# A change to a kernel

A Trainium2 kernel in raw Bass. Each change is traced through the code before it is run; then its result is given, and at the end why.

## The inputs

From the reference program:

~~~python
D_MODEL = 1024
BATCH = 1
SEQ = 256
DEPTH = 2
GRID_W = 64
CTX_LEN = 256
BRANCH_WIDTH = D_MODEL // 2
N_BRANCH = 3
HEAD_DIM = 64
NA_HEADS = BRANCH_WIDTH // HEAD_DIM
NA_KH_MAX = 8
NA_KW = 16
ROPE_THETA = 10000.0
NEG_INF = -1e30
POOL_WINDOWS = (2, 4, 8, 16)
POOL_GROUPS = len(POOL_WINDOWS)
POOL_GROUP_DIM = BRANCH_WIDTH // POOL_GROUPS
HY_ORDER = 2
HY_SHORT = 3
HY_EMB_DIM = 33
HY_FILTER_HIDDEN = 64
HY_MIN_DECAY = math.log(1e-2) / 0.3
HY_MAX_DECAY = math.log(1e-2) / 1.5
N_EXPERTS = 16
N_GROUPS = 4
EXPERTS_PER_GROUP = N_EXPERTS // N_GROUPS
TOP_K = 2
EXPERT_FF = D_MODEL // 2
N_MOD = 6
RMS_EPS = 1e-6
POOL_OFF = 3 * BRANCH_WIDTH
HY_OFF = POOL_OFF + BRANCH_WIDTH
GATE_OFF = HY_OFF + (HY_ORDER + 1) * BRANCH_WIDTH
IN_WIDTH = GATE_OFF + N_BRANCH * D_MODEL
kernel_name = 'hybrid_natten_pool_hyena_moe_dit'
~~~

The reference program's inputs, by name, type and shape:

~~~text
x: float32 [1, 256, 1024]
c: float32 [1, 1024]
ctx: float32 [1, 256, 1024]
c_ctx: float32 [1024]
norm1_g: float32 [2, 1024]
norm2_g: float32 [2, 1024]
w_mod: float32 [2, 1024, 6144]
b_mod: float32 [2, 6144]
w_in: float32 [2, 1024, 6656]
rpb: float32 [2, 8, 15, 31]
pool_w: float32 [2, 4, 128, 128]
pool_scale: float32 [2, 512]
hy_short_w: float32 [2, 3, 1536]
hy_short_b: float32 [2, 1536]
hy_w1: float32 [2, 33, 64]
hy_b1: float32 [2, 64]
hy_freq: float32 [2, 64]
hy_w2: float32 [2, 64, 64]
hy_b2: float32 [2, 64]
hy_w3: float32 [2, 64, 2048]
hy_skip: float32 [2, 2, 512]
w_branch: float32 [2, 3, 512, 1024]
w_out: float32 [2, 1024, 1024]
w_router: float32 [1024, 16]
router_bias: float32 [16]
w_gate_e: float32 [2, 16, 1024, 512]
w_up_e: float32 [2, 16, 1024, 512]
w_down_e: float32 [2, 16, 512, 1024]
final_g: float32 [1024]
~~~

## The kernel

This version passes the check below. Parts that the changes do not touch are left out, as marked.

~~~python
from contextlib import ExitStack
import concourse.bass as bass
from concourse import mybir
P = 128
D = 1024
DK = D // P
SEQ = 256
CTX = 256
NT = SEQ + CTX
DEPTH = 2
BW = D // 2
BK = BW // P
# ... lines 13 to 20 left out
MOD_T = N_MOD * DK
# ... lines 22 to 34 left out
RS = 3
RW = 2048
WS = 4
AHEAD = 2
MOD_C = 24
IN_C = 14
MERGE_C = 18
OUT_C = 4
# ... lines 43 to 47 left out
HALVES = 2 * (IN_C + 2 * MERGE_C // 3 + OUT_C)
C_G1, C_G2, C_BMOD = 0, 8, 16
C_PS = C_BMOD + MOD_T
C_TAP = C_PS + BK
# ... lines 52 to 54 left out
C_N = C_FILT + 3
IN_ORDER = [8, 9, 10, 11, 12, 13, 6, 7, 0, 1, 2, 3, 4, 5]
# ... lines 57 to 62 stand in the diff
TWO_PI = 6.283185307179586
def build(nc, a, out):
    ctx = ExitStack()
    with ctx:
        def sb(name, shape, dt=F32):
            return ctx.enter_context(nc.sbuf_tensor(name, shape, dt))
        def sem(name):
            return ctx.enter_context(nc.semaphore(name))
        def sems(name, n=DEPTH):
            return [sem(f"{name}{i}") for i in range(n)]
        def both(name):
            return [sem(name)] * DEPTH
        def tcols(l):
            return NT if l == 0 else SEQ
        def streams(l):
            return 2 if l == 0 else 1
# ... lines 79 to 83 left out
        ring_r = nc.alloc_sbuf_tensor_at("ring_parts", [P, RS, RW], F32R, offset=ring_at)
# ... lines 85 to 98 left out
        ident, perm, tri, ones = (square[:, i, :] for i in range(4))
# ... lines 100 to 120 left out
        def area(o, n):
            assert o + n <= MIX
            return mix[:, o:o + n]
        ys = area(0, 6144).rearrange("p (n c t) -> p n c t", n=3, c=BK)
        qT = ys[:, 0]
        ys_pool = ys[:, 1]
# ... lines 127 to 132 left out
        ys_hi = [mix_r[:, 10240:10240 + 12 * t].rearrange("p (n c t) -> p n c t", n=3, c=BK) for t in (NT, SEQ)]
        ys_lo = mix_r[:, 0:6144].rearrange("p (n c t) -> p n c t", n=3, c=BK)
        wb_hi = mix_r[:, 20480:22528]
        ctx_in, ctx_hi, ctx_lo = (v[:, :, SEQ:NT] for v in (xT, h_hi, h_lo))
        def in_context(l, at):
            return l == 1 and order[at][0] == "merge" and order[at][2] % 6 == 4
        mg_hi = [mix_r[:, 10240:10240 + 8 * t].rearrange("p (k t) -> p k t", k=DK) for t in (NT, SEQ)]
        mg_lo = mix_r[:, 0:4096].rearrange("p (k t) -> p k t", k=DK)
        merged = area(6144, 4096).rearrange("p (k t) -> p k t", k=DK)
# ... lines 142 to 148 stand in the diff
        def by_layer(name, n, rows=P):
            return [area(p[name], n)[0:rows] for p in places]
# ... lines 151 to 160 left out
        mrow = work[:, 3072:4096].rearrange("p (i c) -> p i c", i=2)
# ... lines 162 to 173 left out
        rtmp = area(16384, 512).rearrange("p (i t) -> p i t", i=2)
        rope = area(16896, 512).rearrange("p (i t) -> p i t", i=2)
# ... lines 176 to 181 left out
        gate_t = work[:, 0:1024].rearrange("p (i t) -> p i t", i=2)
# ... lines 183 to 191 left out
        share2 = area(5504, 16).rearrange("p (b x) -> p b x", x=2)
        share = area(5568, 8)
# ... lines 194 to 199 stand in the diff
        cnt_u, over_idx = counts[:, 0:1], counts[:, 1:2]
        wsel = sb("wsel", [P, 2, 4])
# ... lines 202 to 234 left out
        bank = [ctx.enter_context(nc.psum_tensor(f"bank{i}", [P, 512], F32)) for i in range(8)]
# ... lines 236 to 240 left out
        ring_used = sem("ring_used")
        w_h = sem("weight_half_leading")
        w_l = sem("weight_half_split")
        w_u = sem("weight_half_used")
# ... lines 245 to 253 left out
        m_ev = both("mod_rows_copied")
# ... lines 255 to 265 left out
        j_pe = sems("proj_products")
        j_c = both("conv_centre")
        j_d = sems("proj_taken_dve")
        j_a = both("proj_taken_act")
        pw_pe = both("pool_products")
        pw_a = both("pool_scaled")
# ... lines 272 to 292 left out
        g_yl = sem("branch_in_split")
        g_wc = sem("branch_weights_beside_ring")
        g_wh = sem("branch_weights_leading")
        g_wl = sem("branch_weights_split")
        g_pe = sems("merge_products")
        g_t = both("gate_tanh")
# ... lines 299 to 358 left out
        def mbank(i):
            return bank[5 + i % 2]
# ... lines 361 to 381 left out
        def merge_chunk(m):
            n, r = divmod(m, DK)
            return 6 * n + 3 * (r // 4) + 2 * (r % 4 // 2)
        order = [("mod", 0, k) for k in range(DK)]
        for l in range(DEPTH):
            order.append(("in", l, 0))
            for g in range(2 * IN_C - AHEAD):
                if g % 2 == 0:
# ... lines 390 to 405 stand in the diff
            n = (4, 8)[l]
            return i if s == 0 else n + (s - 1) * (n + n // 2) + i
# ... lines 408 to 411 left out
        def expert_chunk(l):
            pieces = {}
# ... lines 414 to 425 left out
        def full_at(idx):
            return 16 * (idx // RS + 1)
# ... lines 428 to 430 left out
        def _(sp):
# ... lines 432 to 449 left out
            def expert_load(l, c):
# ... lines 451 to 477 left out
                src = a[name][l, e].rearrange("(p k) n -> p (k n)", p=P)[:, h * 2048:(h + 1) * 2048]
                sp.dma_start(raw(l, c), src).then_inc(x_full[piece_sem(l, c)], 16)
            def filter_tables(l):
                if l == 0:
                    sp.dma_start(cc[:, 0, :], a["c_cols"]).then_inc(s_ldf[l], 16)
                    sp.dma_start(par[0][:], a["par0"]).then_inc(s_ldf[l], 16)
                for dst, src in ((fz[l], a["filter_in"]), (fw1[l], a["hy_w1"][l]), (fw2[l], a["hy_w2"][l])):
                    sp.dma_start(dst, src).then_inc(s_ldf[l], 16)
                if l == 0:
                    sp.dma_start(square[:], a["square"]).then_inc(s_ld, 16)
                    sp.dma_start(xT[:], a["x_cols"]).then_inc(s_ld, 16)
# ... lines 489 to 501 left out
            def mod_piece(p):
                if p:
                    sp.wait_ge(m_us, p)
                else:
# ... lines 506 to 513 stand in the diff
                for at in range(lo, before_experts[l]):
                    kind, ll, i = order[at]
                    if at == lo and l == 0:
                        filter_tables(l)
                    if at == lo + RS * (1 - l):
                        filter_transforms(l)
                    if at == at_of[("in", l, 1)]:
                        tables(l)
                    if kind == "mod":
                        k = 1
                        src = a["w_mod"][ll, i % DK * P:(i % DK + 1) * P, i // DK * RW:(i // DK + 1) * RW]
                        src = src.rearrange("p (k n) -> p k n", k=1)
                    else:
                        src, k = chunk_src(l, i + {"in": 0, "merge": IN_C, "out": IN_C + MERGE_C}[kind])
                    if kind == "merge" and in_context(l, at):
                        sp.wait_ge(ring_full[at % RS], full_at(at - RS))
                        if i < 6:
                            sp.wait_ge(n_x, 3 * DK)
                        else:
                            sp.wait_ge(ring_used, direct_to[at - 6])
                        for x in range(2):
                            sp.dma_start(ctx_in[:, 4 * x:4 * x + 4], src[:, :, x * SEQ:(x + 1) * SEQ]).then_inc(g_wc, 16)
                        sp.nop().then_inc(ring_full[at % RS], 16)
# ... lines 537 to 549 stand in the diff
                most = sp.value_load(cnt_u[0:1, 0:1], min_val=0, max_val=NT)
                sp.wait_ge(x_hd[l], 16 * l + 1)
                with sp.If(most > CAP[l]):
                    X = CAP[0] // CAP[l]
                    with sp.Fori(0, tcols(l) // CAP[l] - 1) as r:
                        with sp.Fori(0, E_N // X) as q:
# ... lines 556 to 573 left out
        def _(pool):
            for l in range(DEPTH):
                T = tcols(l)
                nt = T // P
                def trail(q, slot, x, raw):
                    pool.wait_ge(w_h, q + 1)
# ... lines 580 to 591 stand in the diff
                        pool.wait_ge(y_z[l], 2 * streams(l) * BK)
# ... lines 593 to 601 stand in the diff
                for m in range(AHEAD, DK):
                    trail(q0 + m0 + 3 * DK + m, m % WS, m % 2, at_of[("out", l, m // 2)] % RS)
# ... lines 604 to 610 left out
                def gather(e, dst, done):
                    pool.indirect_dma_start(
                        out=dst, out_offset=None, in_=h_rows[l][0:tcols(l), :],
                        in_offset=bass.IndirectOffsetOnAxis(ap=e, axis=0)).then_inc(done, 16)
# ... lines 615 to 671 left out
                with pool.Else():
                    if l == 0:
                        pool.nop().then_inc(z_r, 1)
# ... lines 675 to 677 left out
            for k in range(GAINS):
                pool.wait_ge(z_x[DEPTH - 1], 16 * (DEPTH - 1) + 2 * (k + 1))
                pool.tensor_scalar(gained[:, k, :], xT[:, k, 0:SEQ], fin_g[:, k:k + 1], None, ALU.mult).then_inc(n_x, 1)
        @block.tensor
        def _(pe):
            mm = nc.tensor.matmul
# ... lines 684 to 688 left out
            def norm_sum_added(inst, cols):
                pe.wait_ge(n_ad, inst // 2 + 1)
                mm(norm_bank(inst)[:, 0:cols], ones, nrm[:, 1, 0:cols], start=True, stop=True).then_inc(n_mm, 1)
            def mm3(dst, stat, mov, start, stop):
                first = mm(dst, stat[0], mov[0], start=start, stop=False)
                mm(dst, stat[1], mov[0], start=False, stop=False)
                return first, mm(dst, stat[0], mov[1], start=False, stop=stop)
# ... lines 696 to 702 stand in the diff
                if i == 2 and k == 0:
                    pe.wait_ge(m_tk[l], 3 * l + 1)
                if l:
                    pe.wait_ge(s_lds, transforms_to(0) + 16 * (DK * i + k + 1))
                    w = mod_next
                else:
                    at = at_of[("mod", l, DK * i + k)]
                    pe.wait_ge(ring_full[at % RS], full_at(at))
                    w = ring[:, at % RS]
                for c in range(4):
                    last = mm(mbank(i)[32 * c:32 * c + 32, :], csil[:, k, :], w[:, c * 512:(c + 1) * 512],
                              start=k == 0, stop=k == DK - 1)
                last.then_inc(m_us if l else ring_used, 1)
            def filter_in(l, i):
                if i == 0:
                    pe.wait_ge(s_ldf[l], 16 * (8 if l else 5))
                    mm(bank[2][0:HY_H, 0:SEQ], fw1[l], fz[l], start=True, stop=True).then_inc(f_p[l], 1)
                else:
                    pe.wait_ge(f_a[l], 6 * l + 1)
                    mm(bank[3][0:HY_H, 0:SEQ], fw2[l], fhid[l][1], start=True, stop=True).then_inc(f_p[l], 1)
# ... lines 723 to 777 left out
            for l in range(DEPTH):
                T = tcols(l)
                S = streams(l)
                q0 = l * HALVES
                def w_part(slot, k):
                    return w_hi[:, slot, k, :], w_lo[:, slot, k, :]
                def h_part(k, c0, c1):
                    return h_hi[:, k, c0:c1], h_lo[:, k, c0:c1]
                if l:
                    for k in range(DK):
# ... lines 788 to 805 stand in the diff
                        first, last = mm3(bank[6 + j % 2][:, 0:256].rearrange("p (x n) -> p x n", x=2),
# ... lines 807 to 823 stand in the diff
                        pe.wait_ge(f_d[l], 10 * l + 10)
                    elif g >= 2:
# ... lines 826 to 828 left out
                    proj_tile(g)
                    if g == 1:
                        spectra_a(l, 1)
                    elif g == 2:
                        spectra_b(l, 1)
                    if l == 0 and g in MOD_AFTER:
                        i, k = divmod(2 * MOD_AFTER[g], DK)
                        for h in range(2):
                            mod(l, 1 + i, k + h)
# ... lines 838 to 844 stand in the diff
                       ).then_inc(pw_pe[l], 1)
                pe.wait_ge(pw_a[l], 4 * l + BK)
                n = 0
                for o in range(HY_O):
                    for s in range(S):
# ... lines 850 to 852 left out
                        for j in range(2):
# ... lines 854 to 866 stand in the diff
                                for f in range(2):
                                    last = mm(bank[4 + c // 2][:, c % 2 * SEQ + i * P:c % 2 * SEQ + (i + 1) * P],
# ... lines 869 to 878 stand in the diff
                        if u >= 2:
# ... lines 880 to 888 stand in the diff
                def scores(v):
# ... lines 890 to 894 left out
                    if s == 0:
                        for h, rows in enumerate(halves):
                            mm(b[h][:, 0:SEQ], qrot[rows, c, x * P:(x + 1) * P], krot[rows, c, :], start=True, stop=True)
                    for h, rows in enumerate(halves):
                        mm(b[h][:, SEQ:NT] if s == 0 else b[h][:, 0:SEQ], qT[rows, c, s * SEQ + x * P:s * SEQ + (x + 1) * P],
                           kT[rows, c, SEQ:NT], start=True, stop=True).then_inc(a_sc[l], 1)
# ... lines 901 to 923 left out
                for v in range(U + 1):
                    if v + 2 < U:
                        scores(v + 2)
                    if v < U:
# ... lines 928 to 975 stand in the diff
                    if m >= 2:
# ... lines 977 to 979 left out
                    for k in range(DK):
                        if m == 0:
                            pe.wait_ge(h_l, 2 * DK * l + DK + k + 1)
                        first, last = mm3(bank[m % 2][:, 0:T], w_part(m % WS, k), (mg_hi[l][:, k, 0:T], mg_lo[:, k, 0:T]),
                                          k == 0, k == DK - 1)
                        if k == 0 and m:
                            first.then_inc(w_u, 1)
# ... lines 987 to 993 stand in the diff
                norm_sum_added(2 * l + 1, T)
                nt = T // P
                pe.wait_ge(q_io[l], 32 * (l + 1))
                for k in range(DK):
# ... lines 998 to 1000 left out
                    last = mm(bank[7][0:E_N, 0:T], wrt[:, k, :], hTs[2 * l + 1][:, k, 0:T], start=k == 0, stop=k == DK - 1)
# ... lines 1002 to 1275 left out
        def _(act):
# ... lines 1277 to 1312 left out
            def lead_h(inst, k):
                act.wait_ge(n_h, inst * DK + k + 1)
                act.wait_ge(n_c[0], inst * DK + k + 1)
                A(h_hi[:, k, :], hTs[inst][:, k, :], ACT.Copy).then_inc(h_h, 1)
# ... lines 1317 to 1319 left out
            def mod_rows(l, i):
                if l:
# ... lines 1322 to 1328 stand in the diff
                    act.wait_ge(m_co[l], 3 * l + 1)
                A(mrow[:, i % 2, :], mbank(i)[:, :], ACT.Copy).then_inc(m_ev[l], 1)
# ... lines 1331 to 1333 left out
            def spectrum_a(l, o):
                act.wait_ge(f_p[l], 8 * l + 4 + 3 * o)
                A(spec[:, o, 0, :], bank[2][:, :], ACT.Copy)
                A(spec[:, o, 1, :], bank[3][:, :], ACT.Copy).then_inc(f_a[l], 1)
            def spectrum_b(l, o):
                act.wait_ge(f_p[l], 8 * l + 5 + 3 * o)
                A(spec[:, o, 2, :], bank[2][:, :], ACT.Copy).then_inc(act_c, 1)
                A(spec[:, o, 3, :], bank[3][:, :], ACT.Copy)
                act.wait_ge(act_c, 2 * l + o + 1)
                A(spec[0:1, o, 2, :], bank[4][0:1, :], ACT.Copy).then_inc(f_a[l], 1)
            act.wait_ge(s_ldf[0], 16 * 5)
            A(cc[:, 1, :], cc[:, 0, :], ACT.Exp, scale=-1.0).then_inc(s_c, 1)
# ... lines 1346 to 1355 left out
            for l in range(DEPTH):
                T = tcols(l)
                S = streams(l)
                pc = par[l]
                q0 = l * HALVES
                def lead(q, slot, x, raw, full):
                    act.wait_ge(ring_full[raw], full)
                    if not isinstance(q, int) or q >= WS:
                        act.wait_ge(w_u, q - (WS - 1))
                    A(w_hi[:, slot], rview(raw, 8)[:, :, x * P:(x + 1) * P], ACT.Copy).then_inc(w_h, 1)
                def lead_in(q):
                    at = half_at(l, q)
                    lead(q0 + q, q % WS, q % 2, at % RS, full_at(at))
# ... lines 1369 to 1376 left out
                for g in range(12):
                    lead_in(g + AHEAD)
                    act.wait_ge(j_pe[l], g + 1)
# ... lines 1380 to 1382 left out
                    A(dst, bank[g % 2][:, 0:T], ACT.Identity, scale=pc[:, C_TAP + 12 + g:C_TAP + 13 + g],
                      bias=pc[:, C_SB + g:C_SB + g + 1]).then_inc(j_c[l], 1)
                    if g == 1:
                        spectrum_a(l, 1)
                    elif g == 2:
                        spectrum_b(l, 1)
                    if l == 0 and g in (7, 11):
                        mod_rows(l, g // 7 if g == 7 else 2)
                for g in range(12, 16):
                    lead_in(g + AHEAD)
                for c in range(BK):
                    act.wait_ge(pw_pe[l], 4 * l + c + 1)
                    A(ys_pool[:, c, 0:T], bank[c][:, 0:T], ACT.Copy, scale=pc[:, C_PS + c:C_PS + c + 1]
                      ).then_inc(pw_a[l], 1)
                done = [16]
                def take_tiles(n):
# ... lines 1399 to 1413 stand in the diff
                    done[0] += n
                for n in range(2 * S):
                    if n:
                        act.wait_ge(y_f[l], 16 * l + 4 * n)
# ... lines 1418 to 1424 stand in the diff
                    w = NT if units[v][2] == 0 else SEQ
                    for h in range(2):
# ... lines 1427 to 1440 left out
                def attended(v):
# ... lines 1442 to 1444 left out
                    A(qT[:, c, col:col + P], bank[6 + v % 2][:, 0:P], ACT.Copy).then_inc(a_o[l], 1)
# ... lines 1446 to 1460 left out
                def branch_in(n, h):
                    at = at_of[("merge", l, 6 * n + 3 * h + 1)]
                    if l and h:
                        act.wait_ge(g_wc, 32 * (n + 1))
                    else:
                        act.wait_ge(ring_full[at % RS], full_at(at))
                    if l == 0 and n + h:
                        act.wait_ge(g_pe[l], 2 * DK * n + 8 * h - 1)
                    elif l and n:
                        act.wait_ge(g_pe[l], 2 * DK * (n - 1) + 8 * h + 7)
                    if l and h:
                        A(ctx_hi, ctx_in, ACT.Copy).then_inc(g_wh, 1)
                    else:
                        A(wb_hi, ring[:, at % RS], ACT.Copy).then_inc(g_wh, 1)
# ... lines 1475 to 1478 left out
                for n in range(3):
                    for m in range(DK):
                        if l == 0 and m % 4 == 0:
                            branch_in(n, m // 4)
                        q = n * DK + m + AHEAD
                        if q < 3 * DK:
# ... lines 1485 to 1494 stand in the diff
                            branch_in(n + 1, 0)
                        if m and n == 2:
# ... lines 1497 to 1507 stand in the diff
                    if m >= 4:
                        norm_square(2 * l + 1, T, S, m - 4)
                    if l + 1 < DEPTH and m in (4, 6):
                        filter_sin(l + 1, m // 6)
                def split(c):
# ... lines 1513 to 1515 left out
                    A(xhi[c % XH], raw(0, c), ACT.Copy).then_inc(x_wh, 1)
# ... lines 1517 to 1527 left out
                A(logit[:, 0:T], bank[7][0:E_N, 0:T], ACT.Copy).then_inc(q_ex[l], 1)
# ... lines 1529 to 1608 left out
        def _(dve):
            V = nc.vector
            chain = [0]
            def link(ins, n=1):
                chain[0] += n
                ins.then_inc(dve_c, 1)
                dve.wait_ge(dve_c, chain[0])
# ... lines 1616 to 1738 left out
            for l in range(DEPTH):
                T = tcols(l)
# ... lines 1741 to 1840 left out
                for i, (src, dst) in enumerate(((qT, qrot), (kT, krot))):
# ... lines 1842 to 1848 stand in the diff
                units = units_of[l]
# ... lines 1850 to 1904 left out
                for n in range(3):
                    for m in range(DK):
                        if l == 0 and m % 4 == 0:
                            branch_in(n, m // 4)
                        dve.wait_ge(g_t[l], 3 * DK * l + n * DK + m + 1)
                        dve.wait_ge(g_pe[l], n * (2 * DK) + 2 * m + 2)
# ... lines 1911 to 1920 left out
                        elif l and m == 6 and n < 2:
                            branch_in(n + 1, 0)
                        if m and n == 2:
# ... lines 1924 to 1930 stand in the diff
                    inst = 2 * l + 1
# ... lines 1932 to 1940 left out
                for m in range(DK):
                    dve.wait_ge(o_pe[l], DK * l + m + 1)
                    for s in range(S):
# ... lines 1944 to 1950 stand in the diff
                    if m >= 3:
# ... lines 1952 to 2259 left out
    perm = np.zeros((P, P))
# ... lines 2261 to 2299 left out
def kernel(x, c, ctx, c_ctx, norm1_g, norm2_g, w_mod, b_mod, w_in, rpb, pool_w, pool_scale,
# ... lines 2301 to 2323 left out
    data["rpb_win"] = pad[:, :, 5 - r + slot, 63 + k - q].reshape(DEPTH, HEADS, P, 6, GRID)
    data["fin_g"] = cols(final_g)
    data["w_router"] = np.asarray(w_router).reshape(DK, P, E_N).transpose(1, 0, 2)
    data["router_bias"] = np.broadcast_to(np.asarray(router_bias), (P, E_N))
    for name, v in (("w_mod", w_mod), ("w_in", w_in), ("pool_w", pool_w), ("hy_w1", hy_w1), ("hy_w2", hy_w2),
# ... lines 2329 to 2335 stand in the diff
        arrays[f"in_{name}"] = v
        aps[name] = nc.dram_tensor(f"in_{name}", v.shape, mybir.dt.from_np(v.dtype), kind="ExternalInput").ap()
# ... lines 2338 to 2341 left out
~~~

## The check

Each version is built for the chip and then run in the instruction-level simulator with its race detector on. The run must end, and the outputs must be finite and agree with the reference within bounds. A version can fail by a data race, a semaphore race, a deadlock, NaN or inf, wrong values, a read of memory that it has not written, or a refusal by the build. The simulator fills memory that was never written with NaN and refuses most reads of bytes that still belong to an earlier tile. The race detector takes semaphore waits and drains, with what follows from them, as order. Queue order serves between TensorE's matmuls and transposes, except in the row-tile case below; on another engine it does not order a compute instruction's write after an earlier compute instruction's read, whatever the distance. It also counts as data races, when nothing orders them, two engines on one PSUM bank and 32-partition quadrant, reads included; two matmuls from different row tiles of one tiling mode into one bank and quadrant; and two Pool instructions in which different Q7 cores both read or both write the same 16 partitions, the cores being counted from each operand's start partition. A wait on an engine's compute instruction covers its earlier compute instructions. Most reads of SBUF or PSUM bytes last written under another tensor's name are refused, padding included.

## Change 1, to the kernel above

~~~diff
--- before.py
+++ after.py
@@ -57,6 +57,10 @@
 GATE_C0 = 14
 MOD_AFTER = {g: p for p, g in enumerate((1, 3, 4, 6, 7, 8, 10, 11))}
 MOD_COLS = {8: 1, 12: 2}
+PRE = [6, 3]
+TAKEN = 16 + PRE[0]
+SHORT, LONG = 0.36, 0.68
+ROOM = dict(start=(9.5, 11.0), rows=1.4, spectra=10.5, inverse=7.5)
 GAINS = 4
 POOL_PAD = 8
 POOL_L = SEQ + 2 * POOL_PAD
@@ -142,7 +146,7 @@
         hTs = [area(10240, 2048 if inst == 3 else 4096).rearrange("p (k t) -> p k t", k=DK) for inst in range(5)]
         cc = area(5376, 6 * DK).rearrange("p (i k) -> p i k", i=3)
         mod_next = area(16384, 2048)
-        mrow_next = area(19968, 512)
+        mrows_next = [area(o, 512) for o in (19968, 19968, 9728)]
         places = [dict(w3s=0, decay=2048, fz=3072, fw1=3328, fw2=3392, fhid=4096, fang=4864, fpm=6144, fraw=8192),
                   dict(w3s=4096, decay=6144, fz=14336, fw1=14592, fw2=14656, fang=14720, fhid=15232, fpm=12288,
                        fraw=18432, late_fpm=8192, late_fraw=0, late_fhid=22016)]
@@ -194,6 +198,8 @@
         pair = area(5584, 8).rearrange("p (i j x) -> p i j x", i=2, j=2)
         y_hi, y_lo = mix_r[:, 15360:16384], mix_r[:, 16384:17408]
         token_of, token_of_zeros = mix_r[:, 5888:6144], mix_r[:, 5888:6400]
+        ahead = sb("gates_ahead", [P, max(PRE[0] * NT, PRE[1] * SEQ)])
+        gates_ahead = [ahead[:, 0:PRE[l] * t].rearrange("p (m t) -> p m t", m=PRE[l]) for l, t in enumerate((NT, SEQ))]
         tidx = sb("tidx", [P, 64], U32)
         didx = sb("didx", [P, 2, 4], U32)
         counts = sb("counts", [P, 2], U32)
@@ -390,16 +396,35 @@
                     order.append(("in", l, (g + AHEAD) // 2))
                 if l == 0 and g in MOD_AFTER:
                     order += [("mod", l, DK + 2 * MOD_AFTER[g] + h) for h in range(2)]
-            order += [("merge", l, i) for i in range(MERGE_C)] + [("out", l, i) for i in range(OUT_C)]
+            first = sorted({merge_chunk(m) for m in range(PRE[l])})
+            order += [("merge", l, i) for i in first + [i for i in range(MERGE_C) if i not in first]]
+            order += [("out", l, i) for i in range(OUT_C)]
             assert len(order) == before_experts[l]
         assert len(order) == MOD_C + DEPTH * (IN_C + MERGE_C + OUT_C)
         at_of = {c: p for p, c in enumerate(order)}
         split_c = [kind in ("in", "out") or kind == "merge" and i % 3 != 1 for kind, _, i in order]
         def half_at(l, q):
-            return at_of[("in", l, q // 2)] if q < 2 * IN_C else at_of[("merge", l, 0)]
-        def fill(l, where):
-            k = 2 // streams(l)
-            return (k, 2 * k, k)[where]
+            return at_of[("in", l, q // 2)] if q < 2 * IN_C else at_of[("merge", l, merge_chunk(q - 2 * IN_C))]
+        def step_us(l, u):
+            return LONG if 4 <= u < 8 or l == 0 and not 8 <= u < 16 else SHORT
+        def fill_plan(l):
+            sizes = [step_us(l, u) for u in range(16 + PRE[l]) for _ in range(DK)]
+            rooms = [ROOM["start"][l]]
+            for n in range(2 * streams(l)):
+                rooms += [ROOM["rows"], ROOM["spectra"], ROOM["inverse"]]
+            plan, at = [], 0
+            for room in rooms:
+                n = 0
+                while at < len(sizes) and room > 0:
+                    room -= sizes[at]
+                    at, n = at + 1, n + 1
+                plan.append(n)
+            left = len(sizes) - at
+            return plan, [left * (u + 1) // 8 - left * u // 8 for u in range(8)]
+        def taken_by(l):
+            plan, swaps = fill_plan(l)
+            ends = [sum(plan[:3 * n + 1]) // DK for n in range(2 * streams(l) + 1)]
+            return [b - a for a, b in zip([0] + ends[1:], ends[1:])] + [16 + PRE[l] - ends[-1]]
         halves_to = [2 * sum(split_c[:i + 1]) for i in range(len(order))]
         direct_to = [i + 1 - sum(split_c[:i + 1]) for i in range(len(order))]
         def gate_up_chunk(l, s, i):
@@ -506,8 +531,10 @@
                     sp.wait_ge(a_o[0], len(units_of[0]))
                 i, k = divmod(p, DK)
                 sp.dma_start(mod_next, a["w_mod"][1, k * P:(k + 1) * P, i * RW:(i + 1) * RW]).then_inc(s_lds, 16)
-            mod_behind = {at_of[("merge", 0, 0)] + 6 * n + i: [8 * n + k for k in ks] for n in range(3)
-                          for i, ks in ((2, (0,)), (3, (1, 2, 3)), (5, (4,)), (6, (5, 6, 7)))}
+            base = at_of[("merge", 0, 0)]
+            mod_behind = {base + 5: [0], base + 6: [1, 2, 3], base + 8: [4], base + 9: [5, 6, 7], base + 11: [8],
+                          base + 12: [9, 10, 11], base + 14: [12], base + 15: [13, 14, 15], base + 17: [16],
+                          base + 18: [17, 18, 19], base + 19: [20], base + 20: [21], base + 21: [22, 23]}
             once_behind = (6, 9, 12)
             for l in range(DEPTH):
                 lo = before_experts[l - 1] if l else 0
@@ -537,13 +564,13 @@
                         continue
                     slot_free(at)
                     sp.dma_start(rview(at % RS, k), src).then_inc(ring_full[at % RS], 16)
+                    if l == 0 and at == base + 20:
+                        sp.wait_ge(g_pe[l], 6 * DK)
+                        filter_tables(l + 1)
                     for p in mod_behind.get(at, []):
                         mod_piece(p)
                     if l and kind == "merge" and i in once_behind:
                         expert_load(l, once_behind.index(i))
-                if l + 1 < DEPTH:
-                    sp.wait_ge(g_pe[l], 6 * DK)
-                    filter_tables(l + 1)
                 for c in range(len(once) if l else 0, EXP_C):
                     expert_load(l, c)
                 sp.wait_ge(q_ix[l], l + 1)
@@ -580,12 +607,18 @@
                     pool.tensor_tensor(w_lo[:, slot], rview(raw, 8)[:, :, x * P:(x + 1) * P],
                                        w_hi[:, slot].bitcast(F32), ALU.subtract).then_inc(w_l, 1)
                 q0 = l * HALVES
-                for q in range(2 * IN_C + AHEAD):
+                def trail_ahead(q):
                     trail(q0 + q, q % WS, q % 2, half_at(l, q) % RS)
+                early = 2 * IN_C + AHEAD + max(0, sum(taken_by(l)[:-1]) - 16 - 1)
+                for q in range(early):
+                    trail_ahead(q)
                 pool.wait_ge(y_m[l], 8 * l + 4 * streams(l))
                 pool.dma_start(rope, a["rope"]).then_inc(r_ld[l], 16)
                 pool.dma_start(colmask, a["colmask"]).then_inc(r_ld[l], 16)
                 for c in range(BK):
+                    if c == 2:
+                        for q in range(early, 2 * IN_C + AHEAD + PRE[l]):
+                            trail_ahead(q)
                     if c >= 2:
                         pool.wait_ge(a_mx[l], 2 * ((c - 2) * 2 * streams(l) + 2))
                     else:
@@ -593,9 +626,12 @@
                     pool.dma_start(bias[:, c % 2], a["rpb_win"][l, 2 * c:2 * c + 2].rearrange("h p s j -> p h s j")
                                    ).then_inc(b_ld[l][c % 2], 16)
                 m0 = 2 * IN_C
-                with pool.Fori(0, 3) as n:
+                for m in range(PRE[l] + AHEAD, DK + AHEAD):
+                    trail_ahead(m0 + m)
+                with pool.Fori(0, 2) as n:
                     for m in range(AHEAD, DK + AHEAD):
-                        trail(n * DK + (q0 + m0 + m), m % WS, m % 2, (at_of[("merge", l, 0)] + merge_chunk(m)) % RS)
+                        trail(n * DK + (q0 + m0 + DK + m), m % WS, m % 2,
+                              (at_of[("merge", l, 6)] + merge_chunk(m)) % RS)
                 pool.wait_ge(h_l, 2 * DK * l + DK + 4)
                 pool.dma_start(wrt, a["w_router"]).then_inc(q_io[l], 16)
                 pool.dma_start(iota, a["iota"]).then_inc(q_io[l], 16)
@@ -696,7 +732,7 @@
             def mod_columns(l, i):
                 pe.wait_ge(m_ev[l], 3 * l + i + 1)
                 for x in range(4):
-                    rows = mrow_next if l else mrow[:, i % 2]
+                    rows = mrows_next[i] if l else mrow[:, i % 2]
                     last = tp(mbank(i)[:, x * P:(x + 1) * P], rows[:, x * P:(x + 1) * P], ident)
                 last.then_inc(m_co[l], 1)
             def mod(l, i, k):
@@ -788,18 +824,24 @@
                         norm_sum(2 * l, NT, k)
                     pe.wait_ge(z_x[l - 1], 16 * l)
                     filters(l, 1)
-                def proj_tile(g):
-                    cols = NT if g >= 20 else T
+                def proj_steps(g):
+                    cols = NT if 20 <= g < 24 else T
+                    q = g if g < 24 else g - 4
                     b = bank[g % 2 if g < 12 else g % 4 if g < 16 else 6 + g % 2]
-                    pe.wait_ge(w_l, q0 + g + 1)
+                    pe.wait_ge(w_l, q0 + q + 1)
                     for k in range(DK):
                         if g == 0:
                             pe.wait_ge(h_l, 2 * DK * l + k + 1)
-                        first, last = mm3(b[:, 0:cols], w_part(g % WS, k), h_part(k, 0, cols), k == 0, k == DK - 1)
+                        first, last = mm3(b[:, 0:cols], w_part(q % WS, k), h_part(k, 0, cols), k == 0, k == DK - 1)
                         if g and k == 0:
-                            first.then_inc(w_u, 1)
-                    last.then_inc(j_pe[l], 1)
-                def value_tile(i, j):
+                            first.then_inc(w_u, 2 if g == 32 else 1)
+                        if k == DK - 1:
+                            last.then_inc(j_pe[l], 1)
+                        yield
+                def proj_tile(g):
+                    for _ in proj_steps(g):
+                        pass
+                def value_steps(i, j):
                     pe.wait_ge(w_l, q0 + 24 + 2 * i + 2)
                     for k in range(DK):
                         w = [v[:, 2 * i:2 * i + 2, k, :] for v in (w_hi, w_lo)]
@@ -807,17 +849,19 @@
                                           h_part(k, j * P, (j + 1) * P), w, k == 0, k == DK - 1)
                         if j + k == 0:
                             first.then_inc(w_u, 2 if i else 1)
-                    last.then_inc(j_pe[l], 1)
-                done = [0]
-                def fill_tiles(n):
-                    for u in range(done[0], done[0] + n):
+                        if k == DK - 1:
+                            last.then_inc(j_pe[l], 1)
+                        yield
+                def all_fill_steps():
+                    for u in range(16 + PRE[l]):
                         if u >= 2:
-                            pe.wait_ge(j_a[l], 16 * l + u - 1)
-                        if u < 8:
-                            proj_tile(16 + u)
-                        else:
-                            value_tile((u - 8) // 4, u % 4)
-                    done[0] += n
+                            pe.wait_ge(j_a[l], TAKEN * l + u - 1)
+                        yield from value_steps((u - 8) // 4, u % 4) if 8 <= u < 16 else proj_steps(16 + u)
+                steps = all_fill_steps()
+                plan, swap_plan = fill_plan(l)
+                def fill_steps(n):
+                    for _ in range(n):
+                        next(steps)
                 for g in range(16):
                     if g in (14, 15):
                         pe.wait_ge(f_a[l], 6 * l + 6)
@@ -838,7 +882,7 @@
                     if l == 0 and g in MOD_COLS:
                         mod_columns(l, MOD_COLS[g])
                 pe.wait_ge(m_tk[l], 3 * l + 3)
-                fill_tiles(fill(l, 0))
+                fill_steps(plan[0])
                 for c in range(BK):
                     pe.wait_ge(j_d[l], 12 + c + 1)
                     mm(bank[c][:, 0:T], poolw[:, c, :], ypool[:, c, 0:T], start=True, stop=True
@@ -854,13 +898,12 @@
                             for c in range(BK):
                                 last = tp(bank[4 + j][:, c * P:(c + 1) * P], hy_f[:, j, c, :], ident)
                             last.then_inc(y_tp[l], 1)
-                        if n:
-                            fill_tiles(fill(l, 0))
+                        fill_steps(plan[3 * n + 1])
                         pe.wait_ge(y_zt[l], 8 * l + 2 * n + 2)
                         for f in (0, 2, 1, 3):
                             mm(bank[f][:], dft_z[:, f * P:(f + 1) * P], zt[:, f // 2, :], start=True, stop=True
                                ).then_inc(y_f[l], 1)
-                        fill_tiles(fill(l, 1))
+                        fill_steps(plan[3 * n + 2])
                         pe.wait_ge(y_m[l], 8 * l + 2 * n + 2)
                         for c in range(BK):
                             for i in range(2):
@@ -869,10 +912,8 @@
                                               hy_y[:, 2 * i + f, c * P:(c + 1) * P], dft_i[:, 2 * i + f, :],
                                               start=f == 0, stop=f == 1)
                             last.then_inc(y_i[l], 1)
-                        fill_tiles(fill(l, 2))
+                        fill_steps(plan[3 * n + 3])
                         n += 1
-                pe.wait_ge(j_pe[l], 32)
-                pe.nop().then_inc(w_u, 2)
                 for i, src in enumerate((qT, kT)):
                     for c in range(BK):
                         u = i * BK + c
@@ -880,9 +921,12 @@
                             pe.wait_ge(r_d[l], 8 * l + u - 1)
                         elif u == 0:
                             pe.wait_ge(y_z[l], 2 * S * BK)
-                            pe.wait_ge(j_a[l], 16 * l + 16)
-                        mm(bank[6 + u % 2][:, 0:SEQ], perm, src[:, c, 0:SEQ], start=True, stop=True
+                            pe.wait_ge(j_a[l], TAKEN * l + 8)
+                        mm(bank[2 + u % 2][:, 0:SEQ], perm, src[:, c, 0:SEQ], start=True, stop=True
                            ).then_inc(r_pe[l], 1)
+                        fill_steps(swap_plan[u])
+                pe.wait_ge(j_pe[l], 32 + PRE[l])
+                pe.nop().then_inc(w_u, 1)
                 pe.wait_ge(r_d[l], 8 * l + 8)
                 units = units_of[l]
                 U = len(units)
@@ -928,48 +972,64 @@
                         transposes(v)
                     if v:
                         values(v - 1)
+                def gate(n, m, done, carry=None):
+                    pe.wait_ge(w_l, n * DK + (q0 + 2 * IN_C + m + 1))
+                    for k in range(DK):
+                        first, last = mm3(bank[m % 2][:, 0:T], w_part(m % WS, k), h_part(k, 0, T), k == 0, k == DK - 1)
+                        if k == 0 and carry is not None:
+                            first.then_inc(carry, 1)
+                    last.then_inc(done, 1)
+                def branch(n, m, done, carry=None):
+                    h, r = divmod(m, 4)
+                    bslot = at_of[("merge", l, 6 * n + 3 * h + 1)] % RS
+                    if m == 0:
+                        pe.wait_ge(g_yl, n + (3 * l + 1))
+                    if r == 0:
+                        pe.wait_ge(g_wl, n * 2 + (6 * l + h + 1))
+                    for k in range(BK):
+                        if l and h:
+                            w = [v[:, r // 2 * 4 + k, r % 2 * P:(r % 2 + 1) * P] for v in (ctx_hi, ctx_lo)]
+                        else:
+                            w = [v.rearrange("p (k n) -> p k n", k=BK)[:, k, r * P:(r + 1) * P]
+                                 for v in (wb_hi, ring_r[:, bslot])]
+                        y = [v[:, n, k, 0:T] for v in (ys_hi[l], ys_lo)]
+                        first, last = mm3(bank[2 + m % 2][:, 0:T], w, y, k == 0, k == BK - 1)
+                        if k == 0 and carry is not None:
+                            first.then_inc(carry, 1)
+                    last.then_inc(g_pe[l], done)
+                pieces = [0]
+                def next_mod(n):
+                    for p in range(pieces[0], pieces[0] + n):
+                        mod(1, p // DK, p % DK)
+                    pieces[0] += n
                 pe.wait_ge(a_o[l], U)
                 for n in range(3):
                     for m in range(DK):
-                        h, r = divmod(m, 4)
-                        b_at = at_of[("merge", l, 3 * h + 1)]
-                        bslot = b_at % RS
-                        pe.wait_ge(w_l, n * DK + (q0 + 2 * IN_C + m + 1))
                         pe.wait_ge(g_d[l], n * DK + (m + 1))
-                        def gate(carry):
-                            for k in range(DK):
-                                first, last = mm3(bank[m % 2][:, 0:T], w_part(m % WS, k), h_part(k, 0, T),
-                                                  k == 0, k == DK - 1)
-                                if k == 0 and carry is not None:
-                                    first.then_inc(carry, 1)
-                            last.then_inc(g_pe[l], 1)
-                        def branch(carry):
-                            for k in range(BK):
-                                if l and h:
-                                    w = [v[:, r // 2 * 4 + k, r % 2 * P:(r % 2 + 1) * P] for v in (ctx_hi, ctx_lo)]
-                                else:
-                                    w = [v.rearrange("p (k n) -> p k n", k=BK)[:, k, r * P:(r + 1) * P]
-                                         for v in (wb_hi, ring_r[:, bslot])]
-                                y = [v[:, n, k, 0:T] for v in (ys_hi[l], ys_lo)]
-                                first, last = mm3(bank[2 + m % 2][:, 0:T], w, y, k == 0, k == BK - 1)
-                                if k == 0 and carry is not None:
-                                    first.then_inc(carry, 1)
-                            last.then_inc(g_pe[l], 1)
-                        if r < 3:
-                            gate(w_u if m == 4 else None)
-                            if m == 0:
-                                pe.wait_ge(g_yl, n + (3 * l + 1))
-                            if r == 0:
-                                pe.wait_ge(g_wl, n * 2 + (6 * l + h + 1))
-                            branch(w_u)
+                        if n == 0 and m < PRE[l]:
+                            if m == 4:
+                                gate(0, PRE[l], j_pe[l], ring_used)
+                                next_mod(1)
+                            branch(0, m, 2, w_u if m == 4 else None)
+                        elif n == 0 and l == 0:
+                            branch(0, m, 2)
+                            if m == DK - 1:
+                                next_mod(1)
+                                gate(0, m, j_pe[l], ring_used)
+                        elif m % 4 < 3:
+                            gate(n, m, g_pe[l], w_u if m == 4 else None)
+                            branch(n, m, 1, w_u)
                         else:
-                            branch(None)
-                            gate(ring_used)
-                        if l == 0:
-                            mod(1, n, m)
-                            if n and m == 2:
-                                mod_columns(1, n - 1)
-                    pe.wait_ge(g_pe[l], n * (2 * DK) + (2 * DK))
+                            branch(n, m, 1)
+                            gate(n, m, g_pe[l], ring_used)
+                        if l == 0 and (n or m in (3, 5)):
+                            next_mod(1)
+                        if l == 0 and n and m == 5:
+                            mod_columns(1, n - 1)
+                    if n == 0 and l == 0:
+                        pe.wait_ge(j_pe[l], 32 + DK)
+                    else:
+                        pe.wait_ge(g_pe[l], n * (2 * DK) + (2 * DK))
                     pe.nop().then_inc(w_u, 1)
                 for m in range(DK):
                     pe.wait_ge(w_l, q0 + 2 * IN_C + 3 * DK + m + 1)
@@ -987,7 +1047,9 @@
                     last.then_inc(o_pe[l], 1)
                     if l + 1 < DEPTH and m in (1, 4):
                         filter_in(l + 1, m // 4)
-                    if l == 0 and m == 2:
+                    if l == 0 and m < 4:
+                        next_mod(1)
+                    if l == 0 and m == 5:
                         mod_columns(1, 2)
                 pe.wait_ge(o_pe[l], DK * l + DK)
                 pe.nop().then_inc(w_u, 1)
@@ -1322,7 +1384,7 @@
                     act.wait_ge(m_us, DK * (i + 1))
                     if i:
                         act.wait_ge(m_co[l], 3 * l + i)
-                    A(mrow_next, mbank(i)[:, :], ACT.Copy).then_inc(m_ev[l], 1)
+                    A(mrows_next[i], mbank(i)[:, :], ACT.Copy).then_inc(m_ev[l], 1)
                     return
                 act.wait_ge(ring_used, direct_to[at_of[("mod", l, DK * i + DK - 1)]])
                 if i == 2:
@@ -1399,15 +1461,19 @@
                     for g in range(done[0], done[0] + n):
                         if g < 24:
                             lead_in(g + AHEAD)
-                        elif g % 4 == 0:
+                        elif g in (24, 28):
                             for x in range(2):
                                 lead_in(26 + (g - 24) // 2 + x)
+                        if g >= 32:
+                            lead_in(g - 4 + AHEAD)
                         act.wait_ge(j_pe[l], g + 1)
                         b = bank[6 + g % 2]
                         if g < 20:
                             A(qT[:, g - 16, 0:T], b[:, 0:T], ACT.Copy, scale=DH ** -0.5).then_inc(j_a[l], 1)
                         elif g < 24:
                             A(kT[:, g - 20, :], b[:, :], ACT.Copy).then_inc(j_a[l], 1)
+                        elif g >= 32:
+                            A(gates_ahead[l][:, g - 32, :], b[:, 0:T], ACT.Copy).then_inc(j_a[l], 1)
                         else:
                             h, j = divmod(g - 24, 4)
                             A(vtok[:, j, h * 256:(h + 1) * 256], b[:, 0:256], ACT.Copy).then_inc(j_a[l], 1)
@@ -1418,7 +1484,8 @@
                     for j in range(2):
                         act.wait_ge(y_tp[l], 8 * l + 2 * n + j + 1)
                         A(zt[:, j, :], bank[4 + j][:, :], ACT.Copy).then_inc(y_zt[l], 1)
-                    take_tiles(sum(fill(l, w) for w in range(3)))
+                    take_tiles(taken_by(l)[n])
+                take_tiles(taken_by(l)[-1])
                 units = units_of[l]
                 U = len(units)
                 def exps(v):
@@ -1485,10 +1552,16 @@
                             at = at_of[("merge", l, merge_chunk(q))]
                         else:
                             at = at_of[("out", l, (q - 3 * DK) // 2)]
-                        lead(q0 + 2 * IN_C + q, q % WS, q % 2, at % RS, full_at(at))
-                        act.wait_ge(g_pe[l], 2 * DK * n + 2 * m + (2 if m % 4 == 3 else 1))
+                        if n or m >= PRE[l]:
+                            lead(q0 + 2 * IN_C + q, q % WS, q % 2, at % RS, full_at(at))
+                        if n == 0 and l == 0:
+                            if m >= PRE[l]:
+                                act.wait_ge(j_pe[l], 32 + m + 1)
+                        elif n or m >= PRE[l]:
+                            act.wait_ge(g_pe[l], 2 * DK * n + 2 * m + (2 if m % 4 == 3 else 1))
                         act.wait_ge(g_d[l], n * DK + m + 1)
-                        A(gate_t[:, m % 2, 0:T], bank[m % 2][:, 0:T], ACT.Tanh, scale=0.5).then_inc(g_t[l], 1)
+                        gate_v = gates_ahead[l][:, m, :] if n == 0 and m < PRE[l] else bank[m % 2][:, 0:T]
+                        A(gate_t[:, m % 2, 0:T], gate_v, ACT.Tanh, scale=0.5).then_inc(g_t[l], 1)
                         if l and m == 2:
                             branch_in(n, 1)
                         elif l and m == 6 and n < 2:
@@ -1497,11 +1570,11 @@
                             lead_merged(m - 1)
                         if m == 1 and n < 2:
                             parts_in(n + 1)
-                        if l == 0 and n and m == 0:
+                        if l == 0 and n and m == 4:
                             mod_rows(1, n - 1)
                 lead_merged(DK - 1)
                 for m in range(AHEAD, DK):
-                    if l == 0 and m == AHEAD:
+                    if l == 0 and m == 6:
                         mod_rows(1, 2)
                     at = at_of[("out", l, m // 2)]
                     lead(q0 + 2 * IN_C + 3 * DK + m, m % WS, m % 2, at % RS, full_at(at))
@@ -1842,7 +1915,7 @@
                     for c in range(BK):
                         u = i * BK + c
                         dve.wait_ge(r_pe[l], 8 * l + u + 1)
-                        link(V.tensor_tensor(rtmp[:, 0, :], bank[6 + u % 2][:, 0:SEQ], rope[:, 1, :], ALU.mult))
+                        link(V.tensor_tensor(rtmp[:, 0, :], bank[2 + u % 2][:, 0:SEQ], rope[:, 1, :], ALU.mult))
                         link(V.tensor_tensor(rtmp[:, 1, :], src[:, c, 0:SEQ], rope[:, 0, :], ALU.mult))
                         V.tensor_tensor(dst[:, c, :], rtmp[:, 0, :], rtmp[:, 1, :], ALU.add).then_inc(r_d[l], 1)
                         dve.wait_ge(r_d[l], 8 * l + u + 1)
@@ -1924,7 +1997,7 @@
                             trail_merged(m - 1)
                         if m == 1 and n < 2:
                             parts_in(n + 1)
-                        if l == 0 and n and m == 3:
+                        if l == 0 and n and m == 6:
                             mod_take(1, n - 1)
                 trail_merged(DK - 1)
                 def squares_added(k):
@@ -1944,7 +2017,7 @@
                         v = xT[:, m, s * SEQ:(s + 1) * SEQ]
                         V.scalar_tensor_tensor(v, bank[m % 2][:, s * SEQ:(s + 1) * SEQ], half_gate[:, m, s:s + 1], v,
                                                ALU.mult, ALU.add).then_inc(o_d[l], 1)
-                    if l == 0 and m == 3:
+                    if l == 0 and m == 6:
                         mod_take(1, 2)
                     if l + 1 < DEPTH and m in (1, 4):
                         angle(l + 1, m // 4)
@@ -2329,7 +2402,7 @@
                     ("hy_w3", hy_w3), ("w_branch", w_branch), ("w_out", w_out), ("w_gate_e", w_gate_e),
                     ("w_up_e", w_up_e), ("w_down_e", w_down_e)):
         data[name] = v
-    nc = bacc.Bacc("TRN2", target_bir_lowering=False, num_devices=1)
+    nc = bacc.Bacc("TRN2", target_bir_lowering=False, num_devices=1, dynamic_dma_scratch_size=4096)
     arrays, aps = {}, {}
     for name, v in data.items():
         v = np.ascontiguousarray(v)
~~~

### Trace

**Step 1. Hunks in order.**
- Constants: PRE, TAKEN = 22, step costs, ROOM.
- `mrows_next`: third row buffer at 9728.
- `gates_ahead`: new SBUF, 3072 fp32 columns.
- Chunk order, `half_at`, `fill_plan`, `taken_by`.
- SP: mod pieces respaced, `filter_tables(1)` moved to `base + 20`.
- Pool: trails split at `early`, Fori cut to two.
- PE: fill tiles become steps, with gates 0..PRE-1 among them; rope products move to banks 2/3; merge and mod schedules rewritten.
- ACT: `take_tiles` counts and gate copies, tanh sources, mod_rows times.
- DVE: rope bank and mod_take times.
- Host: DMA scratch is 4096.

**Step 2. Space.** `ahead` is 3072 × 4 = 12288 B per partition. Going from the 16 KiB carveout to 4096 frees 12288 B, so the sum is unchanged. Whether Pool's DMAs fit the smaller ring is not decided by printed lines.

**Step 3. Chunk order.** For l=0, gates 0..5 need chunks 0, 0, 2, 2, 3, 3, so the order is 0, 2, 3, 1, 4, 5, 6... For l=1 it is 0, 2, 1, 3... Chunks from 6 up keep `base + i`, so the Fori's slot formula still holds for n = 1, 2.

**Step 4. Plan for l=0.** u = 0..7 and 16..21 cost 0.68, the others 0.36; there are 176 steps. Room 9.5 gives 14 steps (13 × 0.68 = 8.84, still below 9.5). The plan then runs 3, 16, 12; 3, 16, 21; 4, 30, 16; 3, 16, 12, a total of 166 with 10 left for swaps. `taken_by` is 5, 5, 6, 4, 2. The first 14 steps touch only u=0 and part of u=1, so no `j_a` wait is met before the pool products. Step index 16 (u=2) falls in `plan[1]`, after the `y_tp` increments. ACT can copy `zt` and take tile 0, which closes the l=0 start.

**Step 5. Weight halves, l=0.** `w_u` reaches 24 at u=8, 26 at u=12, 28 at g=32 ("2 if g == 32"), and 33 at g=37; the nop makes 34. Gate 6's following branch makes 35 and the final nop 36 = 28 + 8. ACT's lead of half 35 needs 32, given at g=36. Pool `early` is 30 + 3 = 33, so half 32 (g=36) is trailed in time. Half 33 (g=37) is trailed at c == 2, which needs `y_z` and not attention. No cycle there.

**Step 6. Merge counters, l=0.** Branches add 2 each, so `g_pe` reaches 16 for n=0. `branch_in(0, 1)` waits for 7, which is first met by 8, after branch 3. Gates 6 and 7 bring `j_pe` to 39 and 40, matching `32 + m + 1`. The two `ring_used` increments follow branches 3 and 7.

**Step 7. Mod pieces.** PE runs 4 in n=0 (m = 3, 4, 5, 7), then 8 and 8, then 4 in the output loop: 24. Piece 1 lies behind `base + 6`, whose slot is freed by gate 6's `ring_used`, and gate 6 precedes `next_mod(1)`. Does `mrows_next[2]` overwrite `merged` (6144..10240)? ACT waits `m_us` 24, and PE reaches that after `h_l` for all split merged rows. The reads are ordered.

**Step 8. `gates_ahead`.** ACT writes it and later reads it itself. The attention round trips between ACT and PE lie between; their exact waits are left out.

**Step 9. Plan for l=1.** `step_us` returns LONG for `4 <= u < 8`, and its second clause needs l == 0, so u = 0..3 cost SHORT = 0.36. `ROOM["start"][1]` is 11.0. After 30 steps, 10.8 is spent and 0.2 is left, so `plan[0]` = 31. Eight steps make a tile: steps 0..7 are u=0, 8..15 are u=1, 16..23 are u=2, 24..30 are u=3.

PE runs `fill_steps(plan[0])` before this loop:
`mm(bank[c][:, 0:T], poolw[:, c, :], ypool[:, c, 0:T] ...).then_inc(pw_pe[l], 1)`.
At step 16, `pe.wait_ge(j_a[l], TAKEN * l + u - 1)` asks for 22 + 1 = 23. `j_a` is one shared semaphore (`both`), and l=0 gives it exactly 16 + 6 = 22.

**Step 10. Can ACT supply the 23rd?** The four printed `j_a` increments are all in `take_tiles`. ACT's order is `lead_in` for g = 12..15, then for each c `act.wait_ge(pw_pe[l], 4 * l + c + 1)` (5 for c=0), then the n loop whose end calls `take_tiles`. `pw_pe` stands at 4 after l=0, and its fifth increment is behind PE's step 16. ACT waits for PE and PE waits for ACT.

Might another line break the cycle? The weights show the same block. u=2 is g=18 and waits `w_l >= q0 + 19`. Half 18 is led only by `lead_in(g + AHEAD)` at g=16 inside `take_tiles`; the earlier loops stop at half 17, and Pool's trail waits for `w_h`. The replaced code used `fill(1, 0)` = 2 tiles, which stayed under u=2.

**Step 11. Remaining places.** Rope banks 2/3 are reused only after `r_d`. For l=1 `w_u` is 31 after the nop behind the swap steps, and five more in the merge make 36. Nothing found there fails earlier.

**Step 12. Forecast.** The cycle of steps 9 and 10 depends on no timing: every schedule that reaches layer 1 stops at PE's seventeenth fill step. The left-out lines leave some doubt over scratch size and races, but the deadlock is the certain fault and the expected first failure.

Verdict before the run: it deadlocks (chance of passing: 5 in 100).

### Result

The version deadlocked.

~~~text
DeadlockException: Deadlock detected!
simulate(): machine quiescent with 33 timeline(s) still parked — deadlock:
  core 0 I-11242: parked on SemWait { wait: SyncWait { sync_type: semaphore, id: 138, ant_name: Some("pool_products"), wait_mode: sem_ge_imm, wait_value: Some(5), wait_reg: None }, receive_overhead_ns: 8 }
  core 0 I-1289: parked on SemWait { wait: SyncWait { sync_type: semaphore, id: 108, ant_name: Some("weight_half_leading"), wait_mode: sem_ge_imm, wait_value: Some(79), wait_reg: None }, receive_overhead_ns: 35 }
[cut]
~~~

## Trying a fix

Steps 9 and 10 found this: `pool_products` 5 is ACT's wait for c=0 of layer 1, and `weight_half_leading` 79 is Pool's trail of half 18 (60 + 18 + 1). The message is cut after these. The starting room must hold at most 16 steps, as `fill(1, 0)` did.

~~~diff
--- before.py
+++ after.py
@@ -61,5 +61,5 @@
 TAKEN = 16 + PRE[0]
 SHORT, LONG = 0.36, 0.68
-ROOM = dict(start=(9.5, 11.0), rows=1.4, spectra=10.5, inverse=7.5)
+ROOM = dict(start=(9.5, 5.5), rows=1.4, spectra=10.5, inverse=7.5)
 GAINS = 4
 POOL_PAD = 8
~~~

Fifteen SHORT steps spend 5.4, so `plan[0]` becomes 16 and u=2 starts after the pool products. Layer 1's plan is then 16, 4, 22, 12, 3, 23, 21, with 51 swap steps; `taken_by` is 6, 6, 7 and `early` 30. Tile u=12 starts at index 96, before the swaps, so Pool can trail half 29 and load `rope`. The new risk is value tiles running beside the rope work, or a race that the deadlock hid. Chance of passing: 70 in 100.

The patched version passed the check.

The pass confirms that a 16-step start removes the deadlock, and the check found no race behind it in the patched version, which was not run on a chip. It cures the fault and adds no wait. It gives up 15 of layer 1's 31 steps ahead of the pool products, and its swap steps rise from 36 to 51. The limit of 16 steps comes from ACT's pool loop standing ahead of `take_tiles`; nothing in `fill_plan` enforces it, so another room or step cost can bring the deadlock back. Layer 0's 14 steps need no mending.

## Why change 1 failed

Each engine takes its waits in program order, so work placed ahead of an increment must need nothing that its consumer does only after waiting for that increment. The order comes from the code, and the Trainium skill's architecture page gives each engine its own instruction stream. Before the change `fill(1, 0)` stopped ahead of u = 2, the first tile with a `j_a` wait. A chip would hang too (not run).

The trace in hindsight. The forecast before the run was right, and steps 9 and 10 decided it. Recounted, layer 0's plan totals 166 of 176 steps, `taken_by(0)` is 5, 5, 6, 4, 2, and `w_u` ends n = 0 at 36 in both layers, counted from each layer's `q0`. Steps 2 and 8 left the smaller DMA scratch and the waits guarding `gates_ahead` open because their lines are left out. The patched version keeps both, and the check raises nothing there.

To carry over. When filler work computed from a cost model is placed ahead of an instruction another engine waits for, count per layer how many filler tiles start before it. Check that the consumer releases the banks and leads the weight halves that those tiles wait for before its own wait on that instruction.
